# A change to a kernel

A Trainium2 kernel in raw Bass. Each change is traced through the code before it is run; then its result is given, and at the end why.

## The inputs

From the reference program:

~~~python
D_MODEL = 1024
BATCH = 1
SEQ = 256
DEPTH = 2
N_EVEN = (DEPTH + 1) // 2
N_ODD = DEPTH // 2
EPS = 1e-6
ATTN_WIDTH = D_MODEL // 2
CONV_WIDTH = D_MODEL // 2
DA_HEADS = 4
DA_HEAD_DIM = ATTN_WIDTH // (2 * DA_HEADS)
DA_V_DIM = 2 * DA_HEAD_DIM
Q_BLOCK = 128
CONV_KERNEL = 31
CONV_GROUPS = 8
AB_IN_WIDTH = 3 * ATTN_WIDTH + 2 * CONV_WIDTH
HGRN_HEADS = 8
HGRN_KDIM = D_MODEL // HGRN_HEADS
HGRN_VDIM = D_MODEL // HGRN_HEADS
HGRN_CHUNK = 32
HGRN_IN_WIDTH = 4 * D_MODEL
FFN_DENSE = 2816
N_EXPERTS = 8
TOP_K = 2
FFN_EXPERT = 3584
kernel_name = 'hybrid_diffattn_conformer_hgrn2_moe'
_drawn_inputs = setup_inputs
def setup_inputs(seed: int = 0) -> dict:
    key = jax.random.key(seed)
    ks = jax.random.split(key, 22)
    def normal(k, shape, scale):
        return jax.random.normal(k, shape, jnp.float32) * scale
    def gain(k, shape):
        return 1.0 + normal(k, shape, 0.02)
    return {
        'x': normal(ks[0], (BATCH, SEQ, D_MODEL), 1.0),
        'mix_norm': gain(ks[1], (DEPTH, D_MODEL)),
        'ffn_norm': gain(ks[2], (DEPTH, D_MODEL)),
        'ab_w_in': normal(ks[3], (N_EVEN, D_MODEL, AB_IN_WIDTH), D_MODEL ** -0.5),
        'ab_w_out': normal(ks[4], (N_EVEN, ATTN_WIDTH + CONV_WIDTH, D_MODEL), (ATTN_WIDTH + CONV_WIDTH) ** -0.5),
        'da_q_gain': gain(ks[5], (N_EVEN, DA_HEAD_DIM)),
        'da_k_gain': gain(ks[6], (N_EVEN, DA_HEAD_DIM)),
        'da_lambda': normal(ks[7], (N_EVEN, 4, DA_HEAD_DIM), 0.1),
        'da_subln': gain(ks[8], (N_EVEN, DA_V_DIM)),
        'conv_dw': normal(ks[9], (N_EVEN, CONV_KERNEL, CONV_WIDTH), CONV_KERNEL ** -0.5),
        'conv_dw_bias': normal(ks[10], (N_EVEN, CONV_WIDTH), 0.01),
        'conv_gn_gain': gain(ks[11], (N_EVEN, CONV_WIDTH)),
        'conv_gn_bias': normal(ks[12], (N_EVEN, CONV_WIDTH), 0.01),
        'hgrn_w_in': normal(ks[13], (N_ODD, D_MODEL, HGRN_IN_WIDTH), D_MODEL ** -0.5),
        'hgrn_lb_logits': normal(ks[14], (N_ODD, HGRN_HEADS * HGRN_KDIM), 0.5),
        'hgrn_norm': gain(ks[15], (N_ODD, D_MODEL)),
        'hgrn_w_out': normal(ks[16], (N_ODD, D_MODEL, D_MODEL), D_MODEL ** -0.5),
        'ffn_w_in': normal(ks[17], (N_EVEN, D_MODEL, 2 * FFN_DENSE), D_MODEL ** -0.5),
        'ffn_w_out': normal(ks[18], (N_EVEN, FFN_DENSE, D_MODEL), FFN_DENSE ** -0.5),
        'moe_router': normal(ks[19], (N_ODD, D_MODEL, N_EXPERTS), D_MODEL ** -0.5),
        'moe_w_in': normal(ks[20], (N_ODD, N_EXPERTS, D_MODEL, 2 * FFN_EXPERT), D_MODEL ** -0.5),
        'moe_w_out': normal(ks[21], (N_ODD, N_EXPERTS, FFN_EXPERT, D_MODEL), FFN_EXPERT ** -0.5),
    }
def setup_inputs(seed=0):
    import zlib
    import numpy as np
    out = dict(_drawn_inputs(seed))
    spreads = {}
    factors = {'da_k_gain': 9.224,
     'conv_dw_bias': 3.763,
     'conv_gn_gain': 13.393,
     'conv_gn_bias': 26.574,
     'hgrn_norm': 28.762,
     'da_subln': 6.353,
     'ffn_norm': 6.685}
    for name, (base, spread) in spreads.items():
        noise = np.random.default_rng([zlib.crc32(name.encode()), seed]).standard_normal(out[name].shape)
        drawn = base * np.exp(spread * noise) if base else spread * noise
        out[name] = __import__('jax').numpy.asarray(drawn.astype(out[name].dtype))
    for name, factor in factors.items():
        out[name] = (out[name] * factor).astype(out[name].dtype)
    return out
~~~

## The kernel

This version passes the check below. Parts that the changes do not touch are left out, as marked.

~~~python
import math
from contextlib import ExitStack
import concourse.bass as bass
from concourse import mybir
ALU = mybir.AluOpType
ACT = mybir.ActivationFunctionType
AX = mybir.AxisListType
F32 = mybir.dt.float32
F32R = mybir.dt.float32r
BF16 = mybir.dt.bfloat16
I8 = mybir.dt.int8
I32 = mybir.dt.int32
# ... lines 13 to 21 left out
S = 3
# ... lines 23 to 36 left out
U_FFN = 14
FFN_STEPS = 11
U_HG_IN, N_HG_IN = U_FFN + 3 * FFN_STEPS, 16
U_HG_OUT = U_HG_IN + N_HG_IN
U_MOE = U_HG_OUT + N_OUT
MC = 512
KH = KC // 2
# ... lines 44 to 57 left out
def build(nc, A, out):
    with ExitStack() as ctx:
        def sb(name, shape, dt=F32):
            return ctx.enter_context(nc.sbuf_tensor(name, shape, dt))
        def sem(name):
            return ctx.enter_context(nc.semaphore(name))
        bank = ctx.enter_context(nc.psum_tensor("bank", [P, 8, 512], F32))
# ... lines 65 to 77 left out
        earlier = sb("earlier", [P, TT, NE, NE], I8)
# ... lines 79 to 107 left out
        gate_f, up_f, silu_g, act_f, act_h, act_l = phase([
            ("gate_f", [P, 512], F32), ("up_f", [P, 512], F32), ("silu_g", [P, 512], F32), ("act_f", [P, 512], F32),
            ("act_h", [P, 2, 512], F32R), ("act_l", [P, 2, 512], F32R)])
        key_t, qry_t, val_n, lf_h, lf_l, att, dq, dk, decay, span, lmask, lb = phase([
            ("key_t", [P, HH, T], F32), ("qry_t", [P, HH, T], F32), ("val_n", [P, TT, D], F32),
            ("lf_h", [P, TT, D], F32R), ("lf_l", [P, TT, D], F32R), ("att", [P, HH, 3, P], F32),
            ("dq", [P, 2, 512], F32), ("dk", [P, 2, 512], F32), ("decay", [P, 2, 512], F32), ("span", [P, 5, 2, P], F32R),
# ... lines 115 to 119 left out
            ("hs_h", [P, 2, KC, P], F32R), ("hs_l", [P, 2, KC, P], F32R), ("m_silu", [P, MC], F32), ("m_act", [P, MC], F32),
            ("ma_h", [P, 2, MC], F32R), ("ma_l", [P, 2, MC], F32R), ("y_h", [P, D], F32R), ("y_l", [P, D], F32R),
            ("h_f", [P, TT, KC, P], F32), ("logit", [P, 12, 2, NE], F32), ("pick", [P, 12, 2], F32),
            ("above", [P, 2, TT, NE, NE], F32), ("chosen", [P, 3, 64], BF16),
            ("rank", [P, TT * (NE + 1)], F32), ("comb", [P, TT * (NE + 1)], F32),
            ("row_f", [P, TT, NE], F32), ("row_m", [P, 4, TT, NE], F32),
            ("row_i", [P, 2, TT], I32), ("row_w", [P, 4, TT], F32),
            ("row_v", [P, 4, TT], F32), ("slot_i", [P, 2, TT], I32)])
        x_rows = nc.dram_tensor("x_rows", (SLOTS + 2 * T, D), F32, kind="Internal").ap()
        y_rows = nc.dram_tensor("y_rows", (NR * P, D), F32, kind="Internal").ap()
        out_h, out_l = (v[:].rearrange("p a d -> p (a d)").rearrange("p (c t) -> p c t", t=T) for v in (lf_h, lf_l))
        diag_a = xn[:].rearrange("p a (b t) -> p (a b) t", t=P)
        def diag(n):
            return diag_a[:, n, :] if n < 16 else diag_b[:, n - 16, :]
        def qk_inv_of(i):
            return rs[:, i, :] if i < 2 else p_0[:, i - 2, :, :].rearrange("p h t -> p (h t)")
        gate_t = xn[:].rearrange("p a (b t) -> p (a b) t", t=T)
        def o_sqs(j):
            return key_t[:, 2 * j:2 * j + 2, :].rearrange("p a t -> p (a t)")
        def o_inv(j):
            return qry_t[:, 2 * j:2 * j + 2, :].rearrange("p a t -> p (a t)")
        def o_nrm(j):
            return (dq, dk)[j // 2][:, j % 2, :]
        log_f = att[:, :, 0:2, :].rearrange("p h a t -> p h (a t)")
        w_in = [sem(f"w_in{i}") for i in range(R)]
        w_high, w_used = sem("w_high"), sem("w_used")
        w_low = sem("w_low")
        x_in = [sem(f"x_in{tt}") for tt in range(TT)]
        par_in, lam_in, rout_in, r_gain = sem("par_in"), sem("lam_in"), sem("rout_in"), sem("r_gain")
        mix_in, mix_t, mix_cp = sem("mix_in"), sem("mix_t"), sem("mix_cp")
        half_high, half_low = sem("half_high"), sem("half_low")
        par_in_pool = sem("par_in_pool")
        par_t, par_cp = sem("par_t"), sem("par_cp")
        const, dve_const = sem("const"), sem("dve_const")
        n_sq, n_eps, n_rms, n_rs, n_xn, n_t, n_high, n_low = (
            sem(f"n_{k}") for k in "sq eps rms rs xn t high low".split())
        o_part, x_add = sem("o_part"), sem("x_add")
        lam_d, lam_e, sub_g, lb_d = sem("lam_d"), sem("lam_e"), sem("sub_g"), sem("lb_d")
        c_s, c_g, c_y, c_diag, c_pe, c_sum = (sem(k) for k in "c_s c_g c_y c_diag c_pe c_sum".split())
        qk_raw, qk_sq, qk_ms, qk_ln, qk_rs, q_n, v_cp = (sem(k) for k in "qk_raw qk_sq qk_ms qk_ln qk_rs q_n v_cp".split())
        s_sc, s_mx, s_nm, s_ex, s_rc, s_p0, s_w = (sem(k) for k in "s_sc s_mx s_nm s_ex s_rc s_p0 s_w".split())
        a_t, a_wt, a_o, a_sq, a_ms, a_ln, a_rs, a_of, a_h, a_l = (sem(f"a_{k}") for k in "t wt o sq ms ln rs of h l".split())
# ... lines 162 to 168 stand in the diff
        x_t, x_high, x_rest, x_mid, x_low, r_pad = (sem(k) for k in "x_t x_high x_rest x_mid x_low r_pad".split())
        m_sel, m_gat, m_pt, m_scat, m_hh, m_hl = (sem(f"m_{k}") for k in "sel gat pt scat hh hl".split())
        m_si, m_mul, m_t, m_ah, m_al, m_yh, m_yl, m_sc, m_add, m_o = (sem(f"m_{k}") for k in "si mul t ah al yh yl sc add o".split())
        y_cp, y_out, y_row, y_add = (sem(f"y_{k}") for k in "cp out row add".split())
        y_in = [sem(f"y_in{tt}") for tt in range(TT)]
        x_norm, slot_ok, x_sent, x_fill = (sem(k) for k in "x_norm slot_ok x_sent x_fill".split())
        xe_in = [sem(f"xe_in{b}") for b in range(2)]
        stored = sem("stored")
        n_const = {}
        def in_cols(w):
            return w.rearrange("(c p) f -> p c f", p=P)
        def out_rows(w):
            return w.rearrange("(s c p) d -> s p c d", p=P, c=OC)
        ab_in, ab_out = in_cols(A["ab_w_in"][0]), out_rows(A["ab_w_out"][0])
        ffn_in, ffn_out = in_cols(A["ffn_w_in"][0]), out_rows(A["ffn_w_out"][0])
        hg_in, hg_out = in_cols(A["hgrn_w_in"][0]), out_rows(A["hgrn_w_out"][0])
        FFN_UP = FFN_STEPS * UC
        FIRST_BANKS = (5, 6, 7, 2)
        MOE_UP = MOE_STEPS * MC
        def as_in(t, slot):
            return t[:, slot, :].rearrange("p (c f) -> p c f", c=KC)
        def as_half(t, slot):
            return t[:, slot, :].rearrange("p (c f) -> p c f", c=KH)
        def as_out(t, slot):
            return t[:, slot, :].rearrange("p (c d) -> p c d", c=OC)
        def second(g):
# ... lines 195 to 200 stand in the diff
            return v.rearrange("p a (b s r) -> p a b s r", s=2, r=h)[:, :, :, half, :]
        def moe_experts(r, body, fori):
            u, n0 = U_MOE + r * MOE_UNITS + 4, r * NE
            s0 = n0 * MOE_STEPS
            def expert(e, at, rounds, parity, last):
                for j in range(MOE_STEPS):
                    body(e=e, n=e + n0, q=e + 1 if r else 0, j=j, s=e * MOE_STEPS + (s0 + j), u0=u + (at * MOE_STEPS + j) * STEP_UNITS, rounds=rounds,
                         hb=parity, b=(parity + j) % 2, first=at == 0, last=last)
            if r == 0:
                for e in range(NE):
                    expert(e, e, 0, e % 2, e == NE - 1)
                return
            expert(0, 0, 0, 0, False)
            with fori(0, (NE - 2) // 2) as pair:
                for h in range(2):
                    expert(pair * 2 + (1 + h), 1 + h, pair * (2 * MOE_STEPS), 1 - h, False)
            expert(NE - 1, NE - 1, 0, 1, True)
        def last_scores(g):
            return g if g // 8 == 3 and g % 2 == 0 and g >= 26 else g - 1
        def load(sp, u0, view, src, rounds=0):
            if u0 >= R:
                wait_split(sp, u0 - R, rounds)
            sp.dma_start(view(raw, u0 % R), src).then_inc(w_in[u0 % R], 16)
        def split_high(act, u0, rounds=0):
            act.wait_ge(w_in[u0 % R], 16 * (u0 // R + 1) + 16 * rounds)
            if u0 >= S:
                act.wait_ge(w_used, u0 - S + 1 + R * rounds)
            act.activation(w_h[:, u0 % S, :], raw[:, u0 % R, :], ACT.Copy).then_inc(w_high, 1)
        def split_low(eng, u0, rounds=0):
            eng.wait_ge(w_high, u0 + 1 + R * rounds)
            eng.tensor_tensor(w_l[:, u0 % S, :], raw[:, u0 % R, :], w_h[:, u0 % S, :],
                              ALU.subtract).then_inc(w_low, 1)
        block = ctx.enter_context(nc.Block())
        def param_rows(eng, done, *rows):
            for src, at in rows:
                v = src.rearrange("l (c p) -> (l c) p", p=P)
                eng.dma_start(par_rows[at:at + v.shape[0], :], v).then_inc(done, 16)
        @block.gpsimd
        def _(pool):
            made = [0]
            def step(ins):
                made[0] += 1
# ... lines 243 to 310 left out
            def gate_gain(heads):
                for h in heads:
                    pool.tensor_scalar(gate_t[:, h, :], gate_t[:, h, :], par[:, C_HN + h:C_HN + h + 1], None,
                                       ALU.mult).then_inc(hg_gg, 1)
            pool.wait_ge(hg_ev, 15)
            gate_gain(range(HH - 2))
            pool.wait_ge(hg_z, 2)
            pool.wait_ge(hg_d, 12)
            for g in range(GROUPS):
# ... lines 320 to 324 left out
                for li in range(2):
                    if 2 * p + li < 7:
                        h = LEVELS[2 * p + li]
                        ins = pool.tensor_tensor(half_of(level_of(dk, g, li), h, 0), half_of(k, h, 0),
                                                 half_of(level_of(decay, g, li), h, 0), ALU.mult)
                    elif tt == 0:
                        ins = pool.tensor_tensor(level_of(dk, g, li), k, level_of(decay, g, li), ALU.mult)
                ins.then_inc(sp_k, 1)
            pool.wait_ge(hg_ev, 20)
# ... lines 334 to 362 left out
        def _(sp):
# ... lines 364 to 388 left out
            for i in range(N_HG_IN):
                load(sp, U_HG_IN + i, as_in, hg_in[:, :, HG_ORDER[i]:HG_ORDER[i] + UC])
# ... lines 391 to 393 left out
            def moe_pair(u0, e, step, rounds):
                for up in range(2):
                    for half in range(2):
                        src = in_cols(w1[e])[:, half * KH:(half + 1) * KH, up * MOE_UP + step * MC:up * MOE_UP + (step + 1) * MC]
                        load(sp, u0 + 2 * up + half, as_half, src, rounds)
# ... lines 399 to 421 left out
        def _(dve):
            dve.memset(eps[:], EPS).then_inc(dve_const, 1)
            def add_part(n, tt, half):
                if tt + half < 2:
                    dve.wait_ge(o_part, 3 * (n - 1) + 2 * tt + half + 1)
                else:
                    dve.wait_ge(w_used, (U_FFN, U_HG_IN, U_MOE)[n - 1])
# ... lines 429 to 498 left out
            split_low(dve, 1)
# ... lines 500 to 505 left out
            split_low(dve, 2)
# ... lines 507 to 540 left out
            split_low(dve, 3)
            conv_value(0)
            for u in range(4, N_AB_IN + 1):
                conv_taps(0, 4 * (u - 4), min(4 * (u - 3), TAPS))
                split_low(dve, u)
# ... lines 546 to 574 left out
            row_max(1)
            conv_taps(1, 2, 4)
            row_max(2)
            conv_taps(1, 4, 6)
            row_max(3)
            weights(0, p_0)
            row_max(4)
            row_max(5)
            conv_taps(1, 6, 8)
            weights(1, p_1)
            conv_taps(1, 8, TAPS - PE_TAPS)
            dve.wait_ge(c_pe, 1)
            dve.wait_ge(c_y, 4 * TAPS - 2 * PE_TAPS)
            dve.tensor_tensor(conv_y[:, 2:4, :], bank[:, 0, :].rearrange("p (a t) -> p a t", a=2), conv_y[:, 2:4, :],
                              ALU.add).then_inc(c_sum, 1)
            dve.wait_ge(sub_g, 1)
            for b in range(2):
                dve.wait_ge(a_rs, b + 1)
                dve.scalar_tensor_tensor(out=q_raw[:, b, :], in0=bank[:, 6 + b, :], scalar=par[:, C_SUB:C_SUB + 1], in1=rs[:, b, :],
                                         op0=ALU.mult, op1=ALU.mult).then_inc(a_of, 1)
            for b in range(2):
                dve.wait_ge(a_h, b + 1)
                dve.tensor_tensor(h_l[:, 2 * b:2 * b + 2, :], q_raw[:, b, :].rearrange("p (a t) -> p a t", a=2),
                                  h_h[:, 2 * b:2 * b + 2, :], ALU.subtract).then_inc(a_l, 1)
            for b in range(2):
                dve.wait_ge(g_m, b + 1)
                v = conv_y[:, 2 * b:2 * b + 2, :]
                dve.tensor_tensor(v, v, bank[:, 2 + b, :].rearrange("p (a t) -> p a t", a=2), ALU.subtract).then_inc(g_c, 1)
            split_low(dve, U_AB_OUT + 1)
            for b in range(2):
                dve.wait_ge(g_rs, b + 1)
                v = conv_y[:, 2 * b:2 * b + 2, :]
                dve.tensor_tensor(v, v, rs[:, b, :].rearrange("p (a t) -> p a t", a=2), ALU.mult).then_inc(g_n, 1)
            split_low(dve, U_AB_OUT + 2)
            for b in range(2):
                dve.wait_ge(g_h, b + 1)
                dve.tensor_tensor(h_l[:, 4 + 2 * b:6 + 2 * b, :], conv_y[:, 2 * b:2 * b + 2, :], h_h[:, 4 + 2 * b:6 + 2 * b, :],
                                  ALU.subtract).then_inc(g_l, 1)
            for u in range(U_AB_OUT, U_FFN - 2):
                split_low(dve, u + 3)
            residual_norm(1)
            norm_low(1, C_FFN)
# ... lines 617 to 634 stand in the diff
                    dve.wait_ge(f_low, j2 + s0)
                dve.tensor_tensor(act_f[:], silu_g[:], up_f[:], ALU.mult).then_inc(f_mul, 1)
            def ffn_low(s0, j2, par_s):
                dve.wait_ge(f_high, j2 + (s0 + 1))
                dve.tensor_tensor(act_l[:, par_s, :], act_f[:], act_h[:, par_s, :], ALU.subtract).then_inc(f_low, 1)
            def ffn_step(s0, j, par_s, last=False):
                ffn_mul(s0, j * 2, j * 6 + (U_FFN + (3 * s0 + 1 if s0 else 2)))
                split_low(dve, U_FFN + 3 * s0 + 3, j)
                ffn_low(s0, j * 2, par_s)
                if not last:
                    split_low(dve, U_FFN + 3 * s0 + 4, j)
                    ffn_gate_sum(s0 + 1, j)
                    split_low(dve, U_FFN + 3 * s0 + 5, j)
            ffn_gate_sum(0, 0)
            ffn_step(0, 0, 0)
            ffn_step(1, 0, 1)
            with dve.Fori(0, 4) as j:
                ffn_step(2, j, 0)
                ffn_step(3, j, 1)
            ffn_step(10, 0, 0, True)
            dve.wait_ge(rout_in, 16)
            dve.tensor_tensor(router[:], router[:], par[:, C_FFN + 8:C_FFN + 16].unsqueeze(2).to_broadcast([P, KC, NE]),
                              ALU.mult).then_inc(r_gain, 1)
            residual_norm(2)
            norm_low(2, C_MIX + 8)
            split_low(dve, U_HG_IN + 1)
            split_low(dve, U_HG_IN + 2)
            dve.tensor_tensor(lb[:, 0, :], par[:, C_LB:C_LB + HH], par[:, C_LB:C_LB + HH], ALU.subtract).then_inc(lb_d, 1)
            dve.wait_ge(lb_d, 2)
            dve.reciprocal(lb[:, 2, :], lb[:, 1, :]).then_inc(lb_d, 1)
            dve.wait_ge(lb_d, 3)
            dve.tensor_tensor(lb[:, 3, :], lb[:, 1, :], lb[:, 2, :], ALU.mult).then_inc(lb_d, 1)
            dve.wait_ge(lb_d, 4)
            dve.tensor_tensor(lb[:, 0, :], lb[:, 3, :], lb[:, 3, :], ALU.subtract).then_inc(lb_d, 1)
            dve.wait_ge(lb_d, 5)
            dve.tensor_scalar(lb[:, 4, :], lb[:, 0, :], -1.0, 1.0, ALU.mult, ALU.add).then_inc(lb_d, 1)
            dve.memset(dq[:], 0.0).then_inc(hg_z, 1)
# ... lines 672 to 677 stand in the diff
                        dve.tensor_scalar(log_f[:, h, :], log_f[:, h, :], lb[:, 4, h:h + 1], lb[:, 0, h:h + 1],
                                          ALU.mult, ALU.add).then_inc(hg_z, 1)
# ... lines 680 to 686 stand in the diff
                        tt, hq = q // 2, q % 2
                        dve.wait_ge(hg_h, q + 1)
                        v = slice(hq * 512, (hq + 1) * 512)
                        dve.tensor_tensor(lf_l[:, tt, v], bank[:, 2 + q, :], lf_h[:, tt, v], ALU.subtract).then_inc(hg_l, 1)
            def own(q):
                tt, hq = q // 2, q % 2
                dve.wait_ge(hd, q + 1)
                dve.tensor_tensor(att[:, 4 * hq:4 * hq + 4, 2 * tt, :], bank[:, 2 + q, :].rearrange("p (h t) -> p h t", h=4),
                                  ident[:].unsqueeze(1).to_broadcast([P, 4, P]), ALU.mult).then_inc(hd_cp, 1)
            def decayed(g):
                p, hp, tt = g // 8, (g // 2) % 4, g % 2
                dve.wait_ge(sp_e, g + 1)
                if g >= 2:
                    dve.wait_ge(sp_s, last_scores(g))
                q = qry_t[:, 2 * hp:2 * hp + 2, tt * P:(tt + 1) * P]
                for li in range(2):
                    if 2 * p + li < 7:
                        h = LEVELS[2 * p + li]
                        ins = dve.tensor_tensor(level_of(dq, g, li)[:, :, 0:P // 2].rearrange("p a (b r) -> p a b r", r=h),
                                                half_of(q, h, 1), half_of(level_of(decay, g, li), h, 1), ALU.mult)
                    elif tt == 1:
                        ins = dve.tensor_tensor(level_of(dq, g, li), q, level_of(decay, g, li), ALU.mult)
                ins.then_inc(sp_m, 1)
            def keep(g, li):
                p, hp, tt = g // 8, (g // 2) % 4, g % 2
                b = bank[:, 2 + g % 4, :].rearrange("p (a l t) -> p a l t", a=2, l=2)[:, :, li, :]
                h = LEVELS[min(2 * p + li, 6)]
                if li == 0:
                    dve.wait_ge(sp_s, g + 1)
                    if g >= 8:
                        dve.wait_ge(sp_c1, second(g - 8))
                else:
                    dve.wait_ge(sp_c0, g + 1)
                if 2 * p + li < 7:
                    mask = lmask[:, 2 * p + li, :].rearrange("p (b s r) -> p b s r", s=2, r=h)[:, :, 1, :]
                    dve.copy_predicated(half_of(att[:, 2 * hp:2 * hp + 2, 2 * tt, :], h, 1),
                                        mask.unsqueeze(1).to_broadcast([P, 2, P // (2 * h), h]),
                                        b[:, :, 0:P // 2].rearrange("p a (b r) -> p a b r", r=h)).then_inc((sp_c0, sp_c1)[li], 1)
                elif tt == 1:
                    dve.tensor_copy(att[:, 2 * hp:2 * hp + 2, 1, :], b).then_inc(sp_c1, 1)
            dve.wait_ge(const, n_const["all"])
            own(0)
# ... lines 729 to 741 left out
            split_low(dve, U_HG_OUT + 1)
            dve.wait_ge(hg_gg, HH - 2)
# ... lines 744 to 747 left out
            for j in range(4):
# ... lines 749 to 752 left out
                if j == 3:
                    split_low(dve, U_HG_OUT + 2)
                    dve.wait_ge(hg_gg, HH)
# ... lines 756 to 759 left out
            for u in range(U_HG_OUT, U_MOE - 2):
                split_low(dve, u + 3)
# ... lines 762 to 860 left out
            def mul_after(s, u0, rounds):
                dve.wait_ge(w_used, u0 + 1 + R * rounds)
# ... lines 863 to 865 left out
            def moe_body(e, n, q, j, s, u0, rounds, hb, b, first, last):
# ... lines 867 to 875 left out
                split_low(dve, u0 + 3, rounds)
                moe_low(s, b)
                split_low(dve, u0 + 4, rounds)
# ... lines 879 to 891 left out
                split_low(dve, u0 + 5, rounds)
                mul_after(s + 1, u0 + 3, rounds)
                split_low(dve, u0 + 6, rounds)
# ... lines 895 to 898 left out
                split_low(dve, u0 + 7, rounds)
                if not final:
                    split_low(dve, u0 + 8, rounds)
            turn = [0]
            def moe_round(r):
# ... lines 904 to 909 left out
                if r == 0:
# ... lines 911 to 915 left out
                    split_low(dve, u + 1)
                    split_low(dve, u + 2)
                else:
                    for i in range(3):
                        split_low(dve, u + i)
                    gather_low(n0, 0)
                for i in (3, 4, 5):
                    split_low(dve, u + i)
                mul_after(s0, u + 3, 0)
                split_low(dve, u + 6)
# ... lines 926 to 939 left out
        def _(act):
# ... lines 941 to 986 left out
            def inv_rms(n, count, src, dst, ready, ln, rs_sem, before=None):
                for i in range(n, n + count):
# ... lines 989 to 991 left out
                    act.activation(dst(i), src(i), ACT.Ln, bias=eps[:]).then_inc(ln, 1)
                for i in range(n, n + count):
                    act.wait_ge(ln, i + 1)
# ... lines 995 to 1002 left out
            split_high(act, 1)
            table(ACT.Sigmoid)
            split_high(act, 2)
# ... lines 1006 to 1008 left out
            for u in range(N_AB_IN):
                act.wait_ge(w_used, u + 1)
# ... lines 1011 to 1022 left out
                split_high(act, u + 3)
# ... lines 1024 to 1076 left out
            for u in range(U_AB_OUT, U_FFN - 1):
                split_high(act, u + 3)
            norm_sums(1)
            norm_high(1, C_FFN)
            table(ACT.Silu)
            split_high(act, U_FFN + 2)
            def ffn_gate(s0, j2):
                act.wait_ge(f_gate, j2 + (s0 + 1))
                if not (isinstance(j2, int) and s0 + j2 == 0):
                    act.wait_ge(f_mul, s0 + j2)
                act.activation(silu_g[:], gate_f[:], ACT.Silu).then_inc(f_silu, 1)
            def ffn_high(s0, j2, s_par):
                act.wait_ge(f_mul, s0 + j2 + 1)
                if s0 >= 2:
                    act.wait_ge(w_used, U_FFN + 3 * s0 - 1 + (j2 * 3))
                act.activation(act_h[:, s_par, :], act_f[:], ACT.Copy).then_inc(f_high, 1)
            ffn_gate(0, 0)
            split_high(act, U_FFN + 3)
            ffn_high(0, 0, 0)
            split_high(act, U_FFN + 4)
            split_high(act, U_FFN + 5)
            ffn_gate(1, 0)
            split_high(act, U_FFN + 6)
            ffn_high(1, 0, 1)
            split_high(act, U_FFN + 7)
            split_high(act, U_FFN + 8)
            with act.Fori(0, 4) as j:
                for k in (0, 1):
                    ffn_gate(2 + k, j * 2)
                    split_high(act, U_FFN + 9 + 3 * k, j)
                    ffn_high(2 + k, j * 2, k)
                    split_high(act, U_FFN + 10 + 3 * k, j)
                    split_high(act, U_FFN + 11 + 3 * k, j)
            ffn_gate(10, 0)
            split_high(act, U_FFN + 33)
            ffn_high(10, 0, 0)
            split_high(act, U_FFN + 34)
            norm_sums(2)
            norm_high(2, C_MIX + 8)
            table(ACT.Sigmoid)
            split_high(act, U_HG_IN + 2)
            act.wait_ge(lb_d, 1)
            act.activation(lb[:, 1, :], lb[:, 0, :], ACT.Exp).then_inc(lb_d, 1)
# ... lines 1120 to 1127 stand in the diff
                    act.activation(key_t[:, c:c + 2, :], src, ACT.Sigmoid, scale=-1.0).then_inc(hg_ev, 1)
                elif i < 8:
                    act.activation(qry_t[:, c:c + 2, :], src, ACT.Silu).then_inc(hg_ev, 1)
                elif i < 11:
                    if i == 8:
                        act.wait_ge(n_t, 12)
# ... lines 1134 to 1140 stand in the diff
                        act.wait_ge(hg_d, 3 * 4)
                        act.activation(log_f[:, 2 * q:2 * q + 2, :], log_f[:, 2 * q:2 * q + 2, :], ACT.Ln).then_inc(hg_ln, 1)
                if i == 13:
                    for q in range(4):
                        act.wait_ge(hg_t, q + 1)
                        tt, hq = q // 2, q % 2
                        act.activation(lf_h[:, tt, hq * 512:(hq + 1) * 512], bank[:, 2 + q, :], ACT.Copy).then_inc(hg_h, 1)
            for g in range(GROUPS):
                act.wait_ge(sp_d, g + 1)
                if g >= 2:
                    act.wait_ge(sp_m, g - 1)
                    act.wait_ge(sp_k, g - 1)
                act.activation(decay[:, g % 2, :], bank[:, (0, 1, 6)[g % 3], :], ACT.Exp).then_inc(sp_e, 1)
            table(ACT.Ln)
            def head_square(j):
                act.wait_ge(o_o, j + 1)
                act.activation(o_sqs(j), bank[:, O_BANK[j], :], ACT.Square).then_inc(o_sq, 1)
            def head_log(j):
                act.wait_ge(o_ms, j + 1)
                act.activation(o_inv(j), bank[:, 2 + j, :], ACT.Ln, bias=eps[:]).then_inc(o_ln, 1)
            def head_root(j):
                act.wait_ge(o_ln, j + 1)
                act.activation(o_inv(j), o_inv(j), ACT.Exp, scale=-0.5).then_inc(o_rs, 1)
            def head_high(j):
                act.wait_ge(o_g, j + 1)
                act.activation(out_h[:, 2 * j:2 * j + 2, :], o_nrm(j).rearrange("p (a t) -> p a t", a=2), ACT.Copy).then_inc(o_h, 1)
            head_square(0)
            head_square(1)
            split_high(act, U_HG_OUT + 1)
            head_square(2)
            for j in range(3):
                head_log(j)
            for j in range(3):
                head_root(j)
            head_square(3)
            head_high(0)
            head_log(3)
            head_high(1)
            head_root(3)
            table(ACT.Silu)
            head_high(2)
            act.wait_ge(w_used, U_HG_OUT)
            act.activation(gate_t[:, HH - 2:HH, :], bank[:, 2, :].rearrange("p (a t) -> p a t", a=2), ACT.Silu).then_inc(hg_ev, 1)
            split_high(act, U_HG_OUT + 2)
            head_high(3)
            for u in range(U_HG_OUT, U_MOE - 1):
                split_high(act, u + 3)
# ... lines 1188 to 1200 left out
            split_high(act, U_MOE + 2)
# ... lines 1202 to 1211 left out
            def moe_gate(s, u0, rounds):
                act.wait_ge(w_used, u0 + 1 + R * rounds)
# ... lines 1214 to 1219 left out
            def out_rows(n, i, used):
# ... lines 1221 to 1224 left out
                else:
                    act.wait_ge(w_used, used)
                act.activation(y_f[:, i * 512:(i + 1) * 512], bank[:, 3 + i, :], ACT.Copy).then_inc(y_cp, 1)
            def out_high(n, i, used):
                if i == 0:
                    act.wait_ge(m_o, n + 1)
                else:
                    act.wait_ge(w_used, used)
                act.activation(y_h[:, i * 512:(i + 1) * 512], bank[:, 3 + i, :], ACT.Copy).then_inc(m_yh, 1)
            def moe_body(e, n, q, j, s, u0, rounds, hb, b, first, last):
# ... lines 1235 to 1247 left out
                split_high(act, u0 + 3, rounds)
                moe_high(s, b)
                split_high(act, u0 + 4, rounds)
                moe_gate(s + 1, u0 + 1, rounds)
                split_high(act, u0 + 5, rounds)
# ... lines 1253 to 1257 left out
                split_high(act, u0 + 6, rounds)
# ... lines 1259 to 1264 left out
                split_high(act, u0 + 7, rounds)
                if not final:
                    split_high(act, u0 + 8, rounds)
            turn = [0]
            def moe_round(r):
# ... lines 1270 to 1272 left out
                if r:
                    act.activation(m_silu[:, 0:1], eps[:], ACT.Silu)
                    for i in range(3):
                        split_high(act, u + i)
                gather_high(n0, 0, (5, 6) if r else FIRST_BANKS)
                split_high(act, u + 3)
                split_high(act, u + 4)
                moe_gate(s0, u + 1, 0)
                split_high(act, u + 5)
                split_high(act, u + 6)
# ... lines 1283 to 1291 left out
        def _(pe):
# ... lines 1293 to 1300 left out
            def unit_to_features(u0, b, rounds=0, norm=None, midway=None, halves=False):
                if halves:
                    pe.wait_ge(half_low, 1)
                else:
                    wait_split(pe, u0, rounds)
                wh, wl = as_in(w_h, u0 % S), as_in(w_l, u0 % S)
                for mch in range(2):
                    f = slice(mch * P, (mch + 1) * P)
                    if mch == 1 and midway is not None:
                        midway()
                    for c in range(KC):
                        if norm is not None and mch == 0:
                            pe.wait_ge(n_low, KC * norm + c + 1)
                        if halves and mch == 0 and c == KH:
                            wait_split(pe, u0)
                        last = three(bank[:, b, mch * T:(mch + 1) * T], wh[:, c, f], wl[:, c, f], h_h[:, c, :], h_l[:, c, :],
                                     c == 0, c == KC - 1)
                last.then_inc(w_used, 1)
            def unit_wide(u0, b, rounds=0, norm=None):
                wait_split(pe, u0, rounds)
                wh, wl = as_in(w_h, u0 % S), as_in(w_l, u0 % S)
                for mch in range(2):
                    f = slice(mch * P, (mch + 1) * P)
                    paced = norm is not None and mch == 0
                    def by_low(c):
                        return pe.matmul(bank[:, b + mch, 0:T], wl[:, c, f], h_h[:, c, :], start=False, stop=c == KC - 1,
                                         skip_group_check=True)
                    for c in range(KC):
                        if paced:
                            pe.wait_ge(n_low, KC * norm + c + 1)
                        pe.matmul(bank[:, b + mch, :].rearrange("p (a t) -> p a t", a=2), wh[:, c, f], h_hl[:, :, c, :],
                                  start=c == 0, stop=False, skip_group_check=True)
                        if paced:
                            by_low(c)
                    for c in range(0 if not paced else KC, KC):
                        last = by_low(c)
                last.then_inc(w_used, 1)
            def unit_to_tokens(u0, b, midway=None):
                wait_split(pe, u0)
                wh, wl = as_in(w_h, u0 % S), as_in(w_l, u0 % S)
                for tt in range(TT):
                    if tt == 1 and midway is not None:
                        midway()
                    t = slice(tt * P, (tt + 1) * P)
                    for c in range(KC):
                        last = three(bank[:, b, tt * UC:(tt + 1) * UC], h_h[:, c, t], h_l[:, c, t], wh[:, c, :], wl[:, c, :],
                                     c == 0, c == KC - 1)
                last.then_inc(w_used, 1)
            def unit_out(u0, ah, al, first, last_unit, rounds=0, midway=None):
# ... lines 1350 to 1369 left out
                last.then_inc(w_used, 1)
# ... lines 1371 to 1401 left out
            for u in range(N_AB_IN):
# ... lines 1403 to 1406 left out
                if u < 8:
                    unit_to_features(u, AB_BANK[u], norm=0 if u == 0 else None, halves=u == 0)
                else:
                    unit_to_tokens(u, AB_BANK[u], (lambda: qk_mean(3)) if u == 8 else None)
# ... lines 1411 to 1449 left out
                    last = pe.matmul(bank[:, 6 + b, o + P:o + T], v_n[:, 1, h * P:(h + 1) * P], w_t[:, h, T:T + P], start=False,
                                     stop=True, skip_group_check=True)
                last.then_inc(a_o, 1)
            def from_h(i):
                return (lambda c, tt: h_h[:, 2 * i + c, tt * P:(tt + 1) * P]), (lambda c, tt: h_l[:, 2 * i + c, tt * P:(tt + 1) * P])
            def ab_out_unit(i, midway=None):
                pe.wait_ge(*((a_l, i + 1) if i < 2 else (g_l, i - 1)))
                unit_out(U_AB_OUT + i, *from_h(i), i == 0, i == N_OUT - 1, midway=midway)
            for b in range(2):
                pe.wait_ge(a_sq, b + 1)
                pe.matmul(bank[:, 4 + b, :], mean_all[:], sq[:, b, :], start=True, stop=True).then_inc(a_ms, 1)
            conv_part(1, 11, PE_TAPS).then_inc(c_pe, 1)
            pe.wait_ge(c_sum, 1)
            for b in range(2):
                pe.matmul(bank[:, 2 + b, :], mean_64[:], conv_y[:, 2 * b:2 * b + 2, :], start=True, stop=True).then_inc(g_m, 1)
            def variances():
                for b in range(2):
                    pe.wait_ge(g_sq, b + 1)
                    pe.matmul(bank[:, 2 + b, :], mean_64[:], sq[:, b, :], start=True, stop=True).then_inc(g_v, 1)
            ab_out_unit(0, variances)
            ab_out_unit(1)
            ab_out_unit(2)
            ab_out_unit(3)
            norm_turn(1)
            def ffn_out_unit(s0, j, b, first, last_unit, u0=None):
                pe.wait_ge(f_low, j * 2 + (s0 + 1))
                unit_out(U_FFN + 3 * s0 + 4 if u0 is None else u0, lambda c, tt: act_h[:, b, c * T + tt * P:c * T + (tt + 1) * P],
                         lambda c, tt: act_l[:, b, c * T + tt * P:c * T + (tt + 1) * P], first, last_unit, j)
            def ffn_body(s0, j, b):
                pe.wait_ge(f_gate, j * 2 + (s0 + 1))
                unit_wide(U_FFN + 3 * s0 + 2, 0, j)
                pe.wait_ge(f_up, j * 2 + (s0 + 1))
                unit_wide(U_FFN + 3 * s0 + 3, 2, j)
                ffn_out_unit(s0, j, b, s0 == 0, False)
            unit_wide(U_FFN, 0, norm=1)
            unit_wide(U_FFN + 1, 2)
            ffn_body(0, 0, 0)
            with pe.Fori(0, 4) as j:
                ffn_body(1, j, 1)
                ffn_body(2, j, 0)
            ffn_body(9, 0, 1)
# ... lines 1491 to 1502 stand in the diff
                        pe.wait_ge(hg_ln, 2 * hq + 2)
                        for h in range(4):
                            last = pe.transpose(bank[:, 2 + q, h * P:(h + 1) * P], log_f[:, 4 * hq + h, tt * P:(tt + 1) * P], ident[:])
                        last.then_inc(hg_t, 1)
            def spans(g):
                p, hp, tt = g // 8, (g // 2) % 4, g % 2
                if g >= 3:
                    pe.wait_ge(sp_e, g - 2)
                b = (0, 1, 6)[g % 3]
                mm = span[:, p if p < 3 else 3 + tt, :, :]
                for a in range(2):
                    f = slice((2 * hp + a) * P, (2 * hp + a + 1) * P)
                    pe.matmul(bank[:, b, a * T:(a + 1) * T], lf_h[:, tt, f], mm, start=True, stop=False)
                    last = pe.matmul(bank[:, b, a * T:(a + 1) * T], lf_l[:, tt, f], mm, start=False, stop=True)
                last.then_inc(sp_d, 1)
            def scores(g):
                p, hp, tt = g // 8, (g // 2) % 4, g % 2
                pe.wait_ge(sp_m, g + 1)
                pe.wait_ge(sp_k, g + 1)
                if g >= 4:
                    pe.wait_ge(sp_c0, g - 3)
                    pe.wait_ge(sp_c1, second(g - 4))
                else:
                    pe.wait_ge(hd_cp, g % 4 + 1)
                b = 2 + g % 4
                for a in range(2):
                    for li in range(2):
                        v = slice((2 * a + li) * P, (2 * a + li + 1) * P)
                        if 2 * p + li < 7:
                            last = pe.matmul(bank[:, b, v], dk[:, g % 2, v], dq[:, g % 2, v], start=True, stop=True)
                        elif tt == 1:
                            last = pe.matmul(bank[:, b, v], dk[:, 1 - g % 2, v], dq[:, g % 2, v], start=True, stop=True)
                last.then_inc(sp_s, 1)
            def head_outputs(j):
                pe.wait_ge(sp_c0, GROUPS - 8 + 2 * j + 2)
                pe.wait_ge(sp_c1, second(GROUPS - 8 + 2 * j + 1))
                if j:
                    pe.wait_ge(sp_e, GROUPS - 3 + j)
                for h in (2 * j, 2 * j + 1):
                    o = (h % 2) * T
                    pe.matmul(bank[:, O_BANK[j], o:o + T], val_n[:, 0, h * P:(h + 1) * P], att[:, h, 0:2, :], start=True, stop=False,
# ... lines 1544 to 1553 left out
            pe.wait_ge(hg_ev, 18)
            pe.wait_ge(hg_l, 4)
            spans(0)
            pe.wait_ge(hg_ev, 19)
# ... lines 1558 to 1575 left out
            unit_to_features(U_HG_OUT - 1, 2, midway=lambda: head_means(3))
# ... lines 1577 to 1646 left out
            def moe_in_low_last(u0, b, half, hb, fresh):
# ... lines 1648 to 1658 left out
                last.then_inc(w_used, 1)
            def moe_in(u0, b, half, hb, rounds, fresh=None):
# ... lines 1661 to 1667 left out
                last.then_inc(w_used, 1)
# ... lines 1669 to 1673 left out
            def moe_out(u0, j, half_unit, b, rounds):
# ... lines 1675 to 1685 left out
                last.then_inc(w_used, 1)
            def moe_body(e, n, q, j, s, u0, rounds, hb, b, first, last):
                final, end = last and j == MOE_STEPS - 2, last and j == MOE_STEPS - 1
                if not end:
                    if j == 4:
                        if not last:
                            if turn[0]:
                                pe.wait_ge(m_add, q * 4)
                            elif not first:
# ... lines 1695 to 1775 left out
~~~

## The check

Each version is built for the chip and then run in the instruction-level simulator with its race detector on. The run must end, and the outputs must be finite and agree with the reference within bounds. A version can fail by a data race, a semaphore race, a deadlock, NaN or inf, wrong values, a read of memory that it has not written, or a refusal by the build. The simulator fills memory that was never written with NaN and refuses most reads of bytes that still belong to an earlier tile.

## Change 1, to the kernel above

~~~diff
--- before.py
+++ after.py
@@ -162,7 +162,7 @@
         g_m, g_c, g_sq, g_v, g_ln, g_rs, g_n, g_s, g_h, g_l = (sem(f"g_{k}") for k in "m c sq v ln rs n s h l".split())
         f_silu, f_mul, f_high, f_low = (sem(f"f_{k}") for k in "silu mul high low".split())
         f_gate, f_up = sem("f_gate"), sem("f_up")
-        hg_ev, hg_d, hg_ln, hg_t, hg_h, hg_l, hg_gg, hg_z = (sem(f"hg_{k}") for k in "ev d ln t h l gg z".split())
+        hg_ev, hg_d, hg_ln, hg_t, hg_h, hg_l, hg_gg, hg_z, hg_sum = (sem(f"hg_{k}") for k in "ev d ln t h l gg z sum".split())
         hd, hd_cp, sp_d, sp_e, sp_m, sp_k, sp_s, sp_c0, sp_c1 = (sem(k) for k in "hd hd_cp sp_d sp_e sp_m sp_k sp_s sp_c0 sp_c1".split())
         o_o, o_sq, o_ms, o_ln, o_rs, o_n, o_g, o_h, o_l = (sem(f"o_{k}") for k in "o sq ms ln rs n g h l".split())
         r_act, r_dve, r_lg, r_d, r_e, r_rank, r_flag = (sem(f"r_{k}") for k in "act dve lg d e rank flag".split())
@@ -195,6 +195,8 @@
             return g + 1 - len([n for n in range(g + 1) if n >= GROUPS - 8 and n % 2 == 0])
         def wait_split(eng, u0, rounds=0):
             eng.wait_ge(w_low, u0 + 1 + R * rounds)
+        def hg_bank(i):
+            return 2 * (i % 2) if i < 11 else (2, 1, 0, 1)[i - 11]
         def level_of(t, g, li):
             return t[:, g % 2, :].rearrange("p (a l t) -> p a l t", a=2, l=2)[:, :, li, :]
         def half_of(v, h, half):
@@ -617,18 +619,18 @@
             split_low(dve, U_FFN + 1)
             split_low(dve, U_FFN + 2)
             def parts_sum(out_t, b):
-                return dve.tensor_reduce(out_t[:].rearrange("p (m t) -> p m t", m=2), bank[:, b:b + 2, :].rearrange("p m (a t) -> p m t a", a=2),
+                return dve.tensor_reduce(out_t.rearrange("p (m t) -> p m t", m=2), bank[:, b:b + 2, :].rearrange("p m (a t) -> p m t a", a=2),
                                          AX.X, ALU.add)
             def ffn_gate_sum(s0, j):
                 dve.wait_ge(w_used, j * 6 + (U_FFN + (3 * s0 if s0 else 1)))
                 if s0:
                     dve.wait_ge(f_silu, j * 2 + s0)
-                parts_sum(gate_f, 0).then_inc(f_gate, 1)
+                parts_sum(gate_f[:], 0).then_inc(f_gate, 1)
             def ffn_mul(s0, j2, used):
                 dve.wait_ge(w_used, used)
                 if s0:
                     dve.wait_ge(f_mul, j2 + s0)
-                parts_sum(up_f, 2).then_inc(f_up, 1)
+                parts_sum(up_f[:], 2).then_inc(f_up, 1)
                 dve.wait_ge(f_up, j2 + (s0 + 1))
                 dve.wait_ge(f_silu, j2 + (s0 + 1))
                 if s0:
@@ -672,6 +674,12 @@
             dve.memset(dk[:], 0.0).then_inc(hg_z, 1)
             dve.wait_ge(lb_d, 6)
             for i in range(N_HG_IN - 1):
+                if i < 11:
+                    dve.wait_ge(w_used, U_HG_IN + i + 1)
+                    if i >= 2:
+                        dve.wait_ge(hg_ev, 2 * (i - 1) if i < 6 else i + 3)
+                    parts_sum(decay[:, i % 2, :], hg_bank(i)).then_inc(hg_sum, 1)
+                    split_low(dve, U_HG_IN + i + 3)
                 if i < 4:
                     dve.wait_ge(hg_ev, 2 * i + 2)
                     for h in (2 * i, 2 * i + 1):
@@ -680,7 +688,7 @@
                         dve.tensor_scalar(key_t[:, h, :], key_t[:, h, :], lb[:, 4, h:h + 1], None, ALU.mult).then_inc(hg_d, 1)
                     dve.wait_ge(hg_z, 2 * i + 4)
                     dve.tensor_scalar(log_f[:, 2 * i:2 * i + 2, :], log_f[:, 2 * i:2 * i + 2, :], 1.2e-38, None, ALU.max).then_inc(hg_d, 1)
-                if i < N_HG_IN - 2:
+                if 11 <= i < N_HG_IN - 2:
                     split_low(dve, U_HG_IN + i + 3)
                 if i == 13:
                     for q in range(4):
@@ -1120,8 +1128,13 @@
             for i in range(N_HG_IN - 1):
                 if i == N_HG_IN - 2:
                     table(ACT.Exp)
-                act.wait_ge(w_used, U_HG_IN + i + 1)
-                src = bank[:, (U_HG_IN + i) % 2, :].rearrange("p (a t) -> p a t", a=2)
+                if i < 11:
+                    split_high(act, U_HG_IN + i + 3)
+                    act.wait_ge(hg_sum, i + 1)
+                    src = decay[:, i % 2, :].rearrange("p (a t) -> p a t", a=2)
+                else:
+                    act.wait_ge(w_used, U_HG_IN + i + 1)
+                    src = bank[:, hg_bank(i), :].rearrange("p (a t) -> p a t", a=2)
                 c = 2 * (i % 4)
                 if i < 4:
                     act.activation(log_f[:, c:c + 2, :], src, ACT.Sigmoid).then_inc(hg_ev, 1)
@@ -1134,7 +1147,7 @@
                     act.activation(gate_t[:, c:c + 2, :], src, ACT.Silu).then_inc(hg_ev, 1)
                 else:
                     act.activation(val_n[:, :, (i - 11) * UC:(i - 10) * UC], src, ACT.Copy).then_inc(hg_ev, 1)
-                if i < N_HG_IN - 2:
+                if 11 <= i < N_HG_IN - 2:
                     split_high(act, U_HG_IN + i + 3)
                 if i == 11:
                     for q in range(4):
@@ -1491,12 +1504,14 @@
             ffn_out_unit(10, 0, 0, False, True, U_FFN + 32)
             norm_turn(2)
             for i in range(N_HG_IN - 1):
-                if i >= 2:
-                    pe.wait_ge(hg_ev, 2 * (i - 1) if i < 6 else i + 3)
+                if 2 <= i < 11:
+                    pe.wait_ge(hg_sum, i - 1)
+                elif i >= 11:
+                    pe.wait_ge(hg_ev, i + 3)
                 if i < 11:
-                    unit_to_features(U_HG_IN + i, (U_HG_IN + i) % 2, norm=2 if i == 0 else None)
+                    unit_wide(U_HG_IN + i, hg_bank(i), norm=2 if i == 0 else None)
                 else:
-                    unit_to_tokens(U_HG_IN + i, (U_HG_IN + i) % 2)
+                    unit_to_tokens(U_HG_IN + i, hg_bank(i))
                 if i == 13:
                     for q in range(4):
                         tt, hq = q // 2, q % 2
~~~

### Trace

1. Hunks in order.
   - Semaphore list: adds `hg_sum`.
   - `hg_bank(i)`: PSUM bank 0 or 2 for i < 11, then 2, 1, 0, 1 for i = 11 to 14.
   - `parts_sum`: takes an access pattern; the FFN callers pass `gate_f[:]` and `up_f[:]`.
   - DVE HGRN loop: for i < 11 a sum of a bank pair into `decay[:, i % 2, :]`, then the split of unit i+3.
   - DVE later split: limited to 11 <= i < 14.
   - ACT: for i < 11 split first, wait `hg_sum`, read `decay`; later units read `hg_bank(i)`.
   - ACT later split: limited to 11 <= i < 14.
   - PE: waits `hg_sum` for 2 <= i < 11, `hg_ev` from 11; `unit_wide` replaces `unit_to_features`.

2. Semaphore and helper. `hg_sum` is incremented only by DVE (`.then_inc(hg_sum, 1)`) and read by ACT and PE, with no clear. The names and the "sum" string match in number, nine each. The visible semaphores number under the 256 on the core, of which some are reserved. `out_t.rearrange` on `gate_f[:]` yields what `out_t[:].rearrange` did, so the FFN is unaltered.

3. Arithmetic of the new unit. `unit_wide` writes, for each mch, `bank[:, b + mch, :]` as two halves, `wh` times `h_hl`, and adds `wl` times `h_h` to columns 0:256. The first matmul has `start=c == 0` over all 512 columns, so later ones accumulate. The sum of the halves is wh·h_h + wl·h_h + wh·h_l, the three products of the older form. Each bank holds a single group, so no flag clearing touches another group.
   Layout: `parts_sum` writes "p (m t)" with m = mch; ACT reads "p (a t)" with a = 2. They match, at 256 tokens each. The reduction has one PSUM input of two banks and an F32 SBUF output, both open to DVE. `decay` is [P, 2, 512] F32, so a [P, 512] slice fits.

4. Does the PE overwrite a bank pair before its sum is read? i=0 uses banks 0 and 1, i=1 uses 2 and 3, with no new wait. The FFN's last reads of these four are in step 10: `ffn_out_unit(10, ...)` waits `f_low` 11, behind `f_mul` 11, which follows both sums on DVE with waits on `f_up` and `f_silu`. So they are drained. At i=2 PE waits `hg_sum` 1, the sum of unit 0; at i=6, 5, the sum of unit 4; at i=10, 9, the sum of unit 8. Each is the previous user of the pair.

5. Could norm 2's transposes still occupy bank 2 or 3? The body of `norm_turn` is left out. `unit_wide(..., norm=2)` waits through `n_low` 24 before the first mch ends, so all eight chunks of the norm have been converted before i=1 writes bank 2. For bank 0 the first wait is `n_low` 17. The FFN begins with `unit_wide(U_FFN, 0, norm=1)` after `norm_turn(1)`, the same form; the printed lines show no transposed chunk left in bank 0, though the omitted body is what would settle it.

6. Handover to the token units. `hg_ev` rises by two for i=0..3 (8), then by one: i=8 gives 13, i=9 gives 14, i=10 gives 15.
   - i=11, bank 2: waits 14, so ACT has read unit 9, itself after `hg_sum` 10. Banks 2 and 3 are free.
   - i=12, bank 1: waits 15, so unit 10's sum of banks 0 and 1 is done.
   - i=13, bank 0: waits 16, covering that sum as well.
   - i=14, bank 1: waits 17, ACT's read of unit 12.
   - The transposes at i=13 use banks 2 to 5. Bank 2 was read by ACT at i=11 (`hg_ev` 16, already waited); bank 3 by the sum of unit 9; 4 and 5 are the FFN output area, consumed before norm 2, and all eight chunks of norm 2 were converted by `n_low` 24 (step 5).
   - `spans(0)` in bank 0 follows `hg_ev` 18 (unit 13); then `hg_ev` 19 covers unit 14 in bank 1.
   PE never shares a bank with a reader here; a pair being summed and the pair being written differ.

7. `decay` reuse while ACT reads it. DVE's wait is `2 * (i - 1) if i < 6 else i + 3`. i=2: 2, both sigmoids of unit 0 done. i=5: 8, unit 3. i=6: 9, unit 4. i=10: 13, unit 8. Each is the reader of the same half. ACT waits `hg_sum` i+1 before reading. The first exponential into `decay` waits `sp_d` 1; PE issues `spans(0)` after `hg_l` 4 and `hg_ev` 18, and ACT's own reads are earlier in its stream, with DVE's writes covered by `hg_sum` 11.

8. Is `decay` memory live at i=0, being in a phase list? In its own list it starts after key_t 8, qry_t 8, val_n 8, lf_h 8, lf_l 8, att 12, dq 4 and dk 4 KiB, that is at 60 KiB. The FFN list totals 2+2+2+2+4+4 = 16 KiB. If the lists share a base, as their use suggests (the `phase` body is left out), FFN buffers stay below `qry_t`'s end and do not meet `decay`. Attention buffers that might reach 60 KiB have accesses on PE, ordered by `w_used` 48, on ACT, ordered by `w_high`, and on DVE and Pool, ordered by DVE's own waits on `c_y` 94 and on `const`. The MoE list is written later. Nothing printed is live there.

9. Deadlock. At i=0 ACT's `split_high(U+3)` waits `w_used` U+1, unit 0 of PE, whose splits U, U+1, U+2 were all made before the loop (`split_high(act, U_FFN + 34)` is U+1; both engines then do U+2). DVE sums unit 0 on the same `w_used`, then `split_low(U+3)` waits ACT's split, which stands before ACT's `hg_sum` wait. Then DVE waits `hg_ev` 2, which ACT gives after `hg_sum` 1. Middle, i=5: PE needs split U+5, made by DVE at i=2, and `hg_sum` 4, made at i=3; DVE needs `hg_ev` 8 from ACT i=3, which needs `hg_sum` 4. All point backwards. i=10: split U+13 on both engines; i=11 to 13 give U+14, U+15, U+16, on ACT after its activation as before. No unit is split twice or skipped, so `w_high` and `w_low` counts keep their meaning.
   `hg_d` 12 comes from i < 4, before ACT's logs. Pool's `hg_ev` 15 is still unit 10.

10. Weight slots. `split_high(u0)` waits `w_used` u0-2, the unit that last used slot u0 % 3; `split_low` follows `w_high`. `unit_wide` increments `w_used` once on its last matmul, and matmuls complete in program order by the Trainium skill. The slot order survives.

11. Weighing. No printed line yields a race, cycle or wrong product. The riskiest access is DVE's write to `decay[:, i % 2, :]` against ACT's double sigmoid read, closed by `dve.wait_ge(hg_ev, 2 * (i - 1) if i < 6 else i + 3)`. The remaining doubt is the omitted phase layout and `norm_turn` banks. The forecast is a pass.

Verdict before the run: it passes the check (chance of passing: 88 in 100).

### Result

The version passed the check.

## Why change 1 passed

A near version failed with a data race:

~~~text
PsumBankConflict: PSUM bank conflict (core 0): PE WRITE(bank) and the earlier Activation READ(bank) both use PSUM bank 0, partitions 0-31, and nothing orders them: the earlier instruction is Activation instruction #243 and engine PE is only synchronized with Activation instructions through #241.
Prior Instruction I-6080 : ACT Activation wait:S[w_used]>=62 out=[dt.float32@val_n_set+768:[[2048, 128], [1024, 2], [1, 256]]] in=[dt.float32@bank_set:[[4096, 128], [1, 512]], 0, 1, 0] func=ActivationFunctionType.Copy  update:S[hg_ev]++1
[cut]
~~~

From that version to this one:

~~~diff
--- before.py
+++ after.py
@@ -197,5 +197,5 @@
             eng.wait_ge(w_low, u0 + 1 + R * rounds)
         def hg_bank(i):
-            return 2 * (i % 2) if i < 11 else (2, 0, 1, 0)[i - 11]
+            return 2 * (i % 2) if i < 11 else (2, 1, 0, 1)[i - 11]
         def level_of(t, g, li):
             return t[:, g % 2, :].rearrange("p (a l t) -> p a l t", a=2, l=2)[:, :, li, :]
~~~

The easiest place to break was the last token unit's bank against `spans(0)`. With `U_HG_IN` = 47, the activation for i=14 waits `w_used` 62, writes `val_n` at offset 768 and raises `hg_ev` to 19. `spans(0)` writes bank `(0, 1, 6)[0]` = 0 after `pe.wait_ge(hg_ev, 18)` and `pe.wait_ge(hg_l, 4)`. The wait for 19 comes only after it. Unit 14 must therefore stay out of bank 0. `(2, 1, 0, 1)[i - 11]` puts unit 13 in bank 0, released by 18, and unit 14 in bank 1, released by 19. The old parity gave the same: (47+13)%2 = 0 and (47+14)%2 = 1.

The near version's `(2, 0, 1, 0)` put unit 14 in bank 0. Its message names exactly that read (`w_used]>=62`, `val_n_set+768`) as Activation #243, with PE synchronized only through #241. The PE write is likely `spans(0)`, since the message does not name its instruction. The deciding order comes from the code. The message and the Trainium skill's PSUM page (two engines on one bank and quadrant collide) give the rule.

The new DVE sums are kept safe by `hg_sum` before PE reuses a pair, and by the `hg_ev` wait before `decay` is reused.

The trace in hindsight. The forecast was right. Step 6 decided it: it matched units 13 and 14, in banks 0 and 1, to `hg_ev` 18 and 19, which is the very order the near version broke. Its values 14, 15, 16 and 17 for i=11 to 14 recount correctly, as do step 7's 2, 8, 9 and 13 and step 8's 60 and 16 KiB. Step 11 named the `decay` reuse as the riskiest access; the near run broke on the bank order that step 6 had closed.

Step 5 rested on the omitted `norm_turn` body, step 8 on the omitted `phase` body, and step 6 assumed the FFN output banks 4 and 5 from omitted lines. The pass settles those doubts for the simulator only; nothing was run on a chip.

To carry over. When a change reassigns PSUM banks across a loop, follow the last units into the code after the loop: check that each later writer's wait count covers the final reader of its bank.
